# Attention softmax rework: meta-token scores, probability normalisation and transposition, and the PSUM bank split of the attention phase

A Trainium2 kernel in Tile, reviewed for correctness before it was run.

## The reference

~~~python
import jax, jax.numpy as jnp
from jax import lax
import numpy as np
D_MODEL = 1024
BATCH = 1
SEQ = 512
DEPTH = 1
DEC_BATCH = 1
DEC_SEQ = 256
PAST_LEN = 128
N_META = 16
MLA_HEADS = 8
QK_NOPE = 64
QK_ROPE = 32
V_HEAD = 64
Q_LORA = 384
KV_LORA = 256
ROPE_THETA = 10000.0
Q_BLOCK = 128
GDN_HEADS = 8
GDN_DK = 64
GDN_DV = 64
CONV_K = 4
CHUNK = 64
MLA_W = MLA_HEADS * V_HEAD
GDN_W = GDN_HEADS * GDN_DV
MIX_W = MLA_W + GDN_W
QKV_W = GDN_HEADS * (2 * GDN_DK + GDN_DV)
D_FF = 4 * D_MODEL
IN_SPLITS = (Q_LORA, KV_LORA, QK_ROPE, QKV_W, GDN_W, GDN_HEADS, GDN_HEADS, GDN_HEADS, GDN_HEADS)
N_IN = Q_LORA + KV_LORA + QK_ROPE + QKV_W + GDN_W + 4 * GDN_HEADS
DN_ALPHA = (2 * DEPTH) ** 0.25
DN_BETA = (8 * DEPTH) ** -0.25
LN_EPS = 1e-5
RMS_EPS = 1e-6
kernel_name = 'hymba_mla_bigdn_deepnorm_encoder'
def _layer_norm(x, g, b):
    xf = x.astype(jnp.float32)
    mu = jnp.mean(xf, -1, keepdims=True)
    var = jnp.mean(jnp.square(xf - mu), -1, keepdims=True)
    return ((xf - mu) * lax.rsqrt(var + LN_EPS) * g.astype(jnp.float32) + b.astype(jnp.float32)).astype(x.dtype)
def _rms_norm(x, g):
    xf = x.astype(jnp.float32)
    return (xf * lax.rsqrt(jnp.mean(xf * xf, -1, keepdims=True) + RMS_EPS) * g.astype(jnp.float32)).astype(x.dtype)
def _l2norm(x):
    return x * lax.rsqrt(jnp.sum(x * x, -1, keepdims=True) + 1e-6)
def _rope_tables(L, dtype):
    inv = ROPE_THETA ** (-jnp.arange(0, QK_ROPE, 2, dtype=jnp.float32) / QK_ROPE)
    ang = jnp.arange(L, dtype=jnp.float32)[:, None] * inv[None, :]
    return jnp.cos(ang)[:, None, :].astype(dtype), jnp.sin(ang)[:, None, :].astype(dtype)
def _rope(x, cos, sin):
    x1, x2 = jnp.split(x, 2, axis=-1)
    return jnp.concatenate([x1 * cos - x2 * sin, x2 * cos + x1 * sin], axis=-1)
def _block_attention(q, k, v):
    B, L, H, Dq = q.shape
    nblk = -(-L // Q_BLOCK)
    qp = jnp.pad(q, ((0, 0), (0, nblk * Q_BLOCK - L), (0, 0), (0, 0)))
    qb = jnp.moveaxis(qp.reshape(B, nblk, Q_BLOCK, H, Dq), 1, 0)
    scale = Dq ** -0.5
    def one(qblk):
        s = jnp.einsum('bqhd,bkhd->bhqk', qblk, k, preferred_element_type=jnp.float32) * scale
        p = jax.nn.softmax(s, axis=-1).astype(v.dtype)
        return jnp.einsum('bhqk,bkhd->bqhd', p, v)
    o = lax.map(one, qb)
    return jnp.moveaxis(o, 0, 1).reshape(B, nblk * Q_BLOCK, H, v.shape[-1])[:, :L]
def _centred_conv(x, w):
    left = (CONV_K - 1) // 2
    return lax.conv_general_dilated(x, w[:, None, :].astype(x.dtype), window_strides=(1,),
                                    padding=[(left, CONV_K - 1 - left)],
                                    dimension_numbers=('NWC', 'WIO', 'NWC'),
                                    feature_group_count=x.shape[-1])
def _gated_delta_chunked(q, k, v, g, beta):
    Bt, Lp, H, DK = q.shape
    DV = v.shape[-1]
    N = Lp // CHUNK
    def blk(t):
        return jnp.moveaxis(t.reshape((Bt, N, CHUNK, H) + t.shape[3:]), 3, 1)
    q, k, v, g, beta = blk(q) * (DK ** -0.5), blk(k), blk(v), blk(g), blk(beta)
    gc = jnp.cumsum(g, axis=-1)
    tri = jnp.tril(jnp.ones((CHUNK, CHUNK), bool))
    strict = jnp.tril(jnp.ones((CHUNK, CHUNK), bool), -1)
    decay = jnp.exp(jnp.where(tri, gc[..., :, None] - gc[..., None, :], -jnp.inf))
    kb = k * beta[..., None]
    m = jnp.where(strict, jnp.einsum('bhncd,bhnsd->bhncs', kb, k) * decay, 0.0)
    rhs = jnp.concatenate([v * beta[..., None], kb * jnp.exp(gc)[..., None]], axis=-1)
    sol = lax.linalg.triangular_solve(m + jnp.eye(CHUNK, dtype=jnp.float32), rhs, left_side=True,
                                      lower=True, unit_diagonal=True)
    u, w = sol[..., :DV], sol[..., DV:]
    attn = jnp.einsum('bhncd,bhnsd->bhncs', q, k) * decay
    qg = q * jnp.exp(gc)[..., None]
    glast = gc[..., -1]
    kdec = k * jnp.exp(glast[..., None] - gc)[..., None]
    def step(S, xs):
        qg_i, w_i, u_i, kd_i, at_i, gl_i = xs
        v_new = u_i - jnp.einsum('bhcd,bhde->bhce', w_i, S)
        o_i = jnp.einsum('bhcd,bhde->bhce', qg_i, S) + jnp.einsum('bhcs,bhse->bhce', at_i, v_new)
        S = S * jnp.exp(gl_i)[..., None, None] + jnp.einsum('bhcd,bhce->bhde', kd_i, v_new)
        return S, o_i
    xs = tuple(jnp.moveaxis(t, 2, 0) for t in (qg, w, u, kdec, attn, glast))
    S0 = jnp.zeros((Bt, H, DK, DV), jnp.float32)
    _, o = lax.scan(step, S0, xs)
    return jnp.transpose(o, (1, 0, 3, 2, 4)).reshape(Bt, Lp, H, DV)
def _gdn_branch(qkv, z, a_f, a_b, b_f, b_b, conv_w, a_log_f, a_log_b, dt_bias_f, dt_bias_b, gdn_norm_g):
    B, L, _ = qkv.shape
    f32 = jnp.float32
    qkv = jax.nn.silu(_centred_conv(qkv, conv_w)).astype(f32)
    q, k, v = jnp.split(qkv, [GDN_HEADS * GDN_DK, 2 * GDN_HEADS * GDN_DK], axis=-1)
    q = _l2norm(q.reshape(B, L, GDN_HEADS, GDN_DK))
    k = _l2norm(k.reshape(B, L, GDN_HEADS, GDN_DK))
    v = v.reshape(B, L, GDN_HEADS, GDN_DV)
    def gate(a, b, a_log, dt_bias):
        gl = -jnp.exp(a_log.astype(f32)) * jax.nn.softplus(a.astype(f32) + dt_bias.astype(f32))
        return gl, jax.nn.sigmoid(b.astype(f32))
    g_f, beta_f = gate(a_f, b_f, a_log_f, dt_bias_f)
    g_b, beta_b = gate(a_b, b_b, a_log_b, dt_bias_b)
    pad = (-N_META) % CHUNK
    def both(tf, tb):
        widths = ((0, 0), (pad, 0)) + ((0, 0),) * (tf.ndim - 2)
        return jnp.concatenate([jnp.pad(tf, widths), jnp.flip(jnp.pad(tb, widths), axis=1)], axis=0)
    o = _gated_delta_chunked(both(q, q), both(k, k), both(v, v), both(g_f, g_b), both(beta_f, beta_b))
    o = (o[:B] + jnp.flip(o[B:], axis=1))[:, pad:]
    o = o * lax.rsqrt(jnp.mean(o * o, -1, keepdims=True) + RMS_EPS) * gdn_norm_g.astype(f32)
    o = o * jax.nn.silu(z.astype(f32).reshape(B, L, GDN_HEADS, GDN_DV))
    return o.reshape(B, L, GDN_W)
def _mixer(h, cos, sin, w_in, g_cq, g_ckv, w_uq, w_uk, w_uv, conv_w, a_log_f, a_log_b,
           dt_bias_f, dt_bias_b, gdn_norm_g, w_out):
    B, L, _ = h.shape
    proj = h @ w_in
    idx = np.cumsum(IN_SPLITS)[:-1].tolist()
    c_q, c_kv, k_r, qkv, z, a_f, a_b, b_f, b_b = jnp.split(proj, idx, axis=-1)
    q = (_rms_norm(c_q, g_cq) @ w_uq).reshape(B, L, MLA_HEADS, QK_NOPE + QK_ROPE)
    q = jnp.concatenate([q[..., :QK_NOPE], _rope(q[..., QK_NOPE:], cos, sin)], axis=-1)
    c_kv = _rms_norm(c_kv, g_ckv)
    k_nope = (c_kv @ w_uk).reshape(B, L, MLA_HEADS, QK_NOPE)
    v = (c_kv @ w_uv).reshape(B, L, MLA_HEADS, V_HEAD)
    k_r = jnp.broadcast_to(_rope(k_r[:, :, None, :], cos, sin), (B, L, MLA_HEADS, QK_ROPE))
    k = jnp.concatenate([k_nope, k_r], axis=-1)
    mla_out = _block_attention(q, k, v).reshape(B, L, MLA_W)
    gdn_out = _gdn_branch(qkv, z, a_f, a_b, b_f, b_b, conv_w, a_log_f, a_log_b, dt_bias_f, dt_bias_b,
                          gdn_norm_g).astype(h.dtype)
    return jnp.concatenate([mla_out, gdn_out], axis=-1) @ w_out
def _encode(x, meta_tokens, ln_in_g, ln_in_b, w_in, g_cq, g_ckv, w_uq, w_uk, w_uv, conv_w, a_log_f, a_log_b,
            dt_bias_f, dt_bias_b, gdn_norm_g, w_out, ln1_g, ln1_b, w_ff1, w_ff2, ln2_g, ln2_b):
    B = x.shape[0]
    h = jnp.concatenate([jnp.broadcast_to(meta_tokens.astype(x.dtype)[None], (B, N_META, D_MODEL)), x], axis=1)
    h = _layer_norm(h, ln_in_g, ln_in_b)
    cos, sin = _rope_tables(h.shape[1], h.dtype)
    for l in range(DEPTH):
        mix = _mixer(h, cos, sin, w_in[l], g_cq[l], g_ckv[l], w_uq[l], w_uk[l], w_uv[l], conv_w[l],
                     a_log_f[l], a_log_b[l], dt_bias_f[l], dt_bias_b[l], gdn_norm_g[l], w_out[l])
        h = _layer_norm(DN_ALPHA * h + mix, ln1_g[l], ln1_b[l])
        ff = jnp.square(jax.nn.relu(h @ w_ff1[l])) @ w_ff2[l]
        h = _layer_norm(DN_ALPHA * h + ff, ln2_g[l], ln2_b[l])
    return h[:, N_META:]
def setup_inputs(seed: int = 0) -> dict:
    key = jax.random.key(seed)
    ks = jax.random.split(key, 32)
    f32 = jnp.float32
    def nrm(i, shape, scale):
        return jax.random.normal(ks[i], shape, f32) * scale
    def gain(i, shape):
        return 1.0 + 0.02 * jax.random.normal(ks[i], shape, f32)
    def dt_bias(i):
        dt = jnp.exp(jax.random.uniform(ks[i], (DEPTH, GDN_HEADS), f32, np.log(1e-3), np.log(1e-1)))
        return dt + jnp.log(-jnp.expm1(-dt))
    return {
        'x_prompt': nrm(0, (BATCH, SEQ, D_MODEL), 1.0),
        'x_sample': nrm(1, (DEC_BATCH, DEC_SEQ, D_MODEL), 1.0),
        'meta_tokens': nrm(2, (N_META, D_MODEL), 1.0),
        'ln_in_g': gain(3, (D_MODEL,)),
        'ln_in_b': nrm(4, (D_MODEL,), 0.02),
        'w_in': nrm(5, (DEPTH, D_MODEL, N_IN), D_MODEL ** -0.5),
        'g_cq': gain(6, (DEPTH, Q_LORA)),
        'g_ckv': gain(7, (DEPTH, KV_LORA)),
        'w_uq': nrm(8, (DEPTH, Q_LORA, MLA_HEADS * (QK_NOPE + QK_ROPE)), Q_LORA ** -0.5),
        'w_uk': nrm(9, (DEPTH, KV_LORA, MLA_HEADS * QK_NOPE), KV_LORA ** -0.5),
        'w_uv': nrm(10, (DEPTH, KV_LORA, MLA_HEADS * V_HEAD), KV_LORA ** -0.5),
        'conv_w': nrm(11, (DEPTH, CONV_K, QKV_W), CONV_K ** -0.5),
        'a_log_f': jnp.log(jax.random.uniform(ks[12], (DEPTH, GDN_HEADS), f32, 1.0, 16.0)),
        'a_log_b': jnp.log(jax.random.uniform(ks[13], (DEPTH, GDN_HEADS), f32, 1.0, 16.0)),
        'dt_bias_f': dt_bias(14),
        'dt_bias_b': dt_bias(15),
        'gdn_norm_g': gain(16, (DEPTH, GDN_DV)),
        'w_out': nrm(17, (DEPTH, MIX_W, D_MODEL), MIX_W ** -0.5 * DN_BETA),
        'ln1_g': gain(18, (DEPTH, D_MODEL)),
        'ln1_b': nrm(19, (DEPTH, D_MODEL), 0.02),
        'w_ff1': nrm(20, (DEPTH, D_MODEL, D_FF), D_MODEL ** -0.5),
        'w_ff2': nrm(21, (DEPTH, D_FF, D_MODEL), D_FF ** -0.5 * DN_BETA),
        'ln2_g': gain(22, (DEPTH, D_MODEL)),
        'ln2_b': nrm(23, (DEPTH, D_MODEL), 0.02),
    }
def reference(x_prompt, x_sample, meta_tokens, ln_in_g, ln_in_b, w_in, g_cq, g_ckv, w_uq, w_uk, w_uv, conv_w,
              a_log_f, a_log_b, dt_bias_f, dt_bias_b, gdn_norm_g, w_out, ln1_g, ln1_b, w_ff1, w_ff2, ln2_g, ln2_b):
    y_prompt = _encode(x_prompt, meta_tokens, ln_in_g, ln_in_b, w_in, g_cq, g_ckv, w_uq, w_uk, w_uv, conv_w,
                       a_log_f, a_log_b, dt_bias_f, dt_bias_b, gdn_norm_g, w_out, ln1_g, ln1_b, w_ff1, w_ff2,
                       ln2_g, ln2_b)
    y_sample = _encode(x_sample, meta_tokens, ln_in_g, ln_in_b, w_in, g_cq, g_ckv, w_uq, w_uk, w_uv, conv_w,
                       a_log_f, a_log_b, dt_bias_f, dt_bias_b, gdn_norm_g, w_out, ln1_g, ln1_b, w_ff1, w_ff2,
                       ln2_g, ln2_b)
    return (y_prompt, y_sample)
_drawn_inputs = setup_inputs
def setup_inputs(seed=0):
    import zlib
    import numpy as np
    out = dict(_drawn_inputs(seed))
    spreads = {}
    factors = {'ln_in_g': 2.747,
     'g_cq': 8.0,
     'g_ckv': 8.0,
     'a_log_b': 2.977,
     'gdn_norm_g': 8.0,
     'ln1_g': 2.772,
     'ln1_b': 2.706,
     'ln2_g': 2.819,
     'ln2_b': 2.909}
    for name, (base, spread) in spreads.items():
        noise = np.random.default_rng([zlib.crc32(name.encode()), seed]).standard_normal(out[name].shape)
        drawn = base * np.exp(spread * noise) if base else spread * noise
        out[name] = __import__('jax').numpy.asarray(drawn.astype(out[name].dtype))
    for name, factor in factors.items():
        out[name] = (out[name] * factor).astype(out[name].dtype)
    return out
~~~

## The kernel before

This version passed the check below.

Parts that the change does not touch are left out, as marked.

~~~python
from contextlib import ExitStack
import numpy as np
import concourse.bass as bass
from concourse import mybir
F32 = mybir.dt.float32
F32R = mybir.dt.float32r
AF = mybir.ActivationFunctionType
ALU = mybir.AluOpType
AX = mybir.AxisListType
PSUM = bass.MemoryType.PSUM
DRAM = bass.MemoryType.DRAM
P = 128
D = 1024
NM, NA, NB = 16, 512, 256
NT = NM + NA + NB
NR = NA + NB
KT = D // P
HT = NT // 2
HR = NR // 2
H0 = NT - HR
NCH = 14
GC = NCH * 64
NPB = 4
FF = 4096
ALPHA = 2.0 ** 0.25
LN_EPS = 1e-5
RMS_EPS = 1e-6
SCALE = 96 ** -0.5
NEG = -(2.0 ** 100)
def lay_consts():
# ... lines 31 to 33 left out
    c["J"] = np.tile(np.eye(64), (2, 1))
# ... lines 35 to 73 left out
_C, _CC = lay_consts()
def lay(inp):
# ... lines 76 to 94 left out
    cols.append(np.tile(inp["gdn_norm_g"][0], 2)[:, None])
# ... lines 96 to 114 left out
CO = dict(lng=0, lnb=8, l1g=16, l1b=24, gcq=32, gckv=35, gng=37, cw=38)
def bc(ap, axis, n):
    s = list(ap.shape)
    s.insert(axis, n)
    return ap.unsqueeze(axis).broadcast_to(s)
def body(ctx, tc, I, O):
    nc = tc.nc
    V, S, G, T = nc.vector, nc.scalar, nc.gpsimd, nc.tensor
    ld = nc.sync.dma_start
    st = nc.sync.dma_start
    NOSYNC = mybir.DependencyInfo(mybir.DependencyClass.NoSync, mybir.DependencyReason.DATA)
    banks = {}
    cut = []
    def banks_set(**bufs):
# ... lines 129 to 136 left out
        for m, b in want[n:]:
            es = ExitStack()
            banks[m] = es.enter_context(tc.tile_pool(name=f"ps_{m}", bufs=b, space=PSUM, reuse_waits="tile"))
            cut.append(((m, b), es))
    ctx.callback(lambda: banks_set())
    def bank(n="b"):
        return banks[n].tile([P, 512], F32, name=n, tag=n)
    def bankc():
        return bank("c") if "c" in banks else bank2()[:, 0, :]
    def bank2():
        return banks["d2"].tile([P, 2, 512], F32, name="d2", tag="d2")
    banks_set(b=3, c=1, d2=2)
    def pool(es, name, bufs, side="right", **kw):
        return es.enter_context(tc.tile_pool(name=name, bufs=bufs, side=side, reuse_waits="tile", **kw))
    tab = {"set": None, "pre": None, "ins": []}
    def act(out, in_, func, **kw):
        want = "silu_and_others" if func == AF.Silu else "natural_log_exp_and_others"
        if tab["set"] != want:
            p = S.preload_act_table_set(want)
            for x in tab["ins"]:
                tc.add_manual_dep(p.ins, x.ins.name, NOSYNC, reason="table set")
            tab.update(set=want, pre=p, ins=[])
        i = S.activation(out, in_, func, **kw)
        tc.add_manual_dep(i.ins, tab["pre"].ins.name, NOSYNC, reason="table set")
        tab["ins"].append(i)
        return i
    cp = ctx.enter_context(tc.tile_pool(name="cp", bufs=1, side="left"))
    cst = cp.tile([P, _C.shape[1]], F32, name="cst")
# ... lines 165 to 168 left out
    cols = cp.tile([P, 86], F32, name="cols")
    def col(n, i=0):
        return cols[:, CO[n] + i:CO[n] + i + 1]
    epsl = cp.tile([P, 1], F32, name="epsl")
    G.memset(epsl, LN_EPS)
    epsr = cp.tile([P, 1], F32, name="epsr")
    G.memset(epsr, RMS_EPS)
    stat = cp.tile([P, 7, 2], F32, name="stat")
# ... lines 177 to 179 left out
    dp = ctx.enter_context(tc.tile_pool(name="dp", bufs=1, space=DRAM))
    def moments(x, n, out, sp_):
        b6 = sp_.tile([P, 2, 6], F32, name="b6")
# ... lines 183 to 185 left out
    def norm_factors(m2, mv, sp_):
        n = m2.shape[1]
        t = sp_.tile([P, n, 2], F32, name=f"t2{n}")
# ... lines 189 to 195 left out
    def norm_stats(x, n, mv, sp_):
        m2 = sp_.tile([P, 1, 2], F32, name="m2")
        moments(x, n, m2[:, 0], sp_)
        norm_factors(m2, mv.rearrange("p (o c) -> p o c", o=1), sp_)
    krD = dp.tile([P, NT], F32, name="krD")
    KD = dp.tile([NPB, P, NT], F32, name="KD")
    VD = dp.tile([NPB, P, 6, P], F32, name="VD")
    MD = dp.tile([P, 512], F32, name="MD")
    QD = dp.tile([8, P, NR], F32, name="QD")
    zD = dp.tile([4, P, NR], F32, name="zD")
    gqp = ctx.enter_context(tc.tile_pool(name="gqp", bufs=1, side="left"))
    e1 = ExitStack()
    htp = pool(e1, "htp", 1)
    hTh = htp.tile([P, KT, NT], F32R, name="hTh")
    hTl = htp.tile([P, KT, NT], F32R, name="hTl")
    wp = pool(e1, "wp", 2)
    def load_w(ti):
        wr = wp.tile([P, KT, P], F32, name="wr")
# ... lines 214 to 218 left out
    for i in range(2):
        b = cvp.tile([P, 7, P], F32, name=f"bd{i}")
# ... lines 221 to 223 left out
    for i in range(2):
        xb = cvp.tile([P, 806], F32, name=f"xb{i}")
# ... lines 226 to 229 left out
    with ExitStack() as e0:
# ... lines 231 to 233 left out
        for t in (0, 1, 2, 3, 4, 5, 6):
            n = P if t else NM
            r0 = 0 if t == 0 else NM + (t - 1) * P
            x = xp.tile([n, D], F32, name=f"x{t}")
# ... lines 238 to 243 left out
        m2 = xp.tile([P, 7, 2], F32, name="m27")
        G.memset(m2[:, 0], 1.0)
        for s, ts in enumerate((range(4), range(4, 7))):
# ... lines 247 to 258 left out
            for k in range(KT):
# ... lines 260 to 268 left out
                full = xs.tile([P, H0], F32, name="full", bufs=4)
# ... lines 270 to 272 left out
    def proj(ti, real=False, wr=None, eng=V):
        if wr is None:
            wr = load_w(ti)
        wh = wp.tile([P, KT, P], F32R, name="wh")
        wl = wp.tile([P, KT, P], F32R, name="wl")
# ... lines 278 to 288 left out
    graw = gp.tile([P, GC], F32, name="graw")
    krt = gp.tile([64, NT], F32, name="krt")
    rk = gp.tile([64, NT], F32, name="rk")
# ... lines 292 to 304 left out
    gt = gp.tile([P, 7, 32], F32, name="gt")
    S.copy(gt, ps[:, :224].rearrange("p (t g) -> p t g", g=32))
    gv = gp.tile([P, 32], F32, name="gv")
    st(gv, I["gates"].broadcast_to([P, 32]))
    ea = gp.tile([P, 16], F32, name="ea")
    act(ea, gv[:, 0:16], AF.Exp)
    x = gp.tile([P, 7, 16], F32, name="gx")
    V.tensor_add(x, gt[:, :, 0:16], bc(gv[:, 16:32], 1, 7))
    ab = gp.tile([P, 7, 16], F32, name="ab")
# ... lines 314 to 316 left out
    den = gp.tile([P, 7, 16], F32, name="den")
# ... lines 318 to 320 left out
    r2 = gp.tile([P, 7, 16], F32, name="r2")
    V.tensor_mul(r2, ab, ab)
    pl = gp.tile([P, 7, 16], F32, name="pl")
# ... lines 324 to 331 left out
    g = gp.tile([P, 7, 16], F32, name="g")
# ... lines 333 to 338 left out
    be = gp.tile([P, 7, 16], F32, name="be")
# ... lines 340 to 343 left out
    for nm, src in (("gcT", g), ("glT", g), ("bT", be)):
        o = gqp.tile([P, 2, 7, 2, 4], F32, name=nm)
        for rho in range(2):
            ps = bank()
            rows = slice(rho * 64, rho * 64 + 64)
            for dr in range(2):
                lt = {"gcT": C("tb") if dr else C("tf"), "glT": C("bd1")[:, rho * 64:rho * 64 + 64], "bT": C("J")}[nm]
                for hp in range(2):
                    T.matmul(ps[hp * 64:hp * 64 + 64, dr * 28:dr * 28 + 28], lhsT=lt[rows, :],
                             rhs=src[rows, :, dr * 8 + 1 - hp:dr * 8 + 8:2], start=True, stop=True)
            S.copy(o[:, :, :, rho, :], ps[:, :56].rearrange("p (d t j) -> p d t j", d=2, j=4))
        gq.append(o.rearrange("p d t r j -> p d (t r) j"))
    gcT, glT, bT = gq
    nbT = gqp.tile([P, 2, NCH, 4], F32, name="nbT")
    V.tensor_scalar_mul(nbT, bT, -1.0)
    gD = dp.tile([2, 5, 56, 64], F32, name="gD")
    for i, src in enumerate((gcT[:, 0], gcT[:, 1], nbT[:, 0])):
        ps = bank()
        cj = gp.tile([P, 4, NCH], F32, name="cj")
        V.tensor_copy(cj, src.rearrange("p c j -> p j c"))
        T.transpose(ps[:56, :P], cj.rearrange("p j c -> p (j c)"), ident)
        row = gp.tile([56, P], F32, name="row", bufs=2)
        S.copy(row, ps[:56, :P])
# ... lines 367 to 370 left out
    egk = gqp.tile([P, 2, NCH, 4], F32, name="egk")
    act(egk, gcT, AF.Exp)
    ekd = gqp.tile([P, 2, NCH, 4], F32, name="ekd")
    V.tensor_sub(ekd, glT, gcT)
    act(ekd, ekd, AF.Exp)
    egl = gqp.tile([P, 2, NCH, 4], F32, name="egl")
    act(egl[0:64], glT[64:128], AF.Exp)
    act(egl[64:128], glT[0:64], AF.Exp)
    ps = bank2()
    kro = gp.tile([P, NT], F32, name="kro")
    for s, (c0, c1) in enumerate(((0, H0), (H0, NT))):
        T.matmul(ps[:, s, :c1 - c0], lhsT=C("sk")[0:64], rhs=krt[:, c0:c1], start=True, stop=True)
        S.copy(kro[:, c0:c1], ps[:, s, :c1 - c0])
    st(krD, kro)
    eg.close()
    ltp = pool(ctx, "ltp", 1, "left")
    LT = ltp.tile([P, 2, 56, 64], F32, name="LT")
    UD = dp.tile([2, NCH, P, 4, 2, 64], F32, name="UD")
    vD = dp.tile([NCH, P, 4, 2, 64], F32, name="vD")
    cnt = [0]
    def ytile():
        return cvp.tile([P, 803], F32, name="y", tag="y", bufs=3)
    def conv(ti, wi, eng=V, ceng=V):
# ... lines 394 to 396 left out
        S.copy(xb[:, 1:401], ps[:, 0, :H0])
        S.copy(xb[:, 532:548], ps[:, 0, 0:NM])
        S.copy(xb[:, 401:529], ps[:, 1, 0:128])
        S.copy(xb[:, 548:804], ps[:, 1, 128:HR])
        y = ps.rearrange("p a c -> p (a c)")[:, 0:803] if wi < 8 else ytile()
        S.mul(y, xb[:, 0:803], col("cw", wi * 4))
        for i in (1, 2, 3):
            if ceng is V:
                V.scalar_tensor_tensor(y, xb[:, i:i + 803], col("cw", wi * 4 + i), y, ALU.mult, ALU.add)
            else:
                t = ceng.tile([P, 803], F32, name="vt", bufs=2)
# ... lines 408 to 412 left out
    def silu_pad(y, ks):
        G.memset(ks[:, 0:48], 0.0)
        G.memset(ks[:, 576:624], 0.0)
        act(ks[:, 48:576], y[:, 0:528], AF.Silu)
        act(ks[:, 624:896], y[:, 531:803], AF.Silu)
        return ks
    def l2(ks, out, scale):
        sq = sp.tile([P, GC], F32, name="sq")
        if scale is None:
            G.tensor_mul(sq, ks, ks)
        else:
            V.tensor_mul(sq, ks, ks)
        k3 = ks.rearrange("p (n c) -> p n c", c=64)
        for s in range(2):
            ps = bank()
            r = ps[:, :448]
            T.matmul(r, lhsT=C("bd1"), rhs=sq[:, s * 448:(s + 1) * 448], start=True, stop=True)
            act(r, r, AF.Ln, bias=epsr)
            act(r, r, AF.Exp, scale=-0.5)
            r3 = r.rearrange("p (n c) -> p n c", c=64)
            ch = slice(s * 7, s * 7 + 7)
            if scale is not None:
                V.scalar_tensor_tensor(out[:, ch], k3[:, ch], scale, r3, ALU.mult, ALU.mult)
            else:
                V.tensor_mul(out[:, ch], k3[:, ch], r3)
    def tokens(src, kt, j, w, mk):
        for i0, n in ((0, 4), (4, 3)):
            ps = mk()
            for i in range(n):
                T.transpose(ps[:, i * P:(i + 1) * P], src[:, (i0 + i) * P:(i0 + i + 1) * P], ident)
            S.copy(kt[:, i0 * P:(i0 + n) * P], ps[:, :n * P])
        k4 = kt.rearrange("p (n h d) -> p n h d", h=2, d=64)
# ... lines 445 to 447 left out
    def vtok(j):
        y = conv(9 + j, 8 + j, eng=(V, V, V, V)[j], ceng=V)
        vs = silu_pad(y, vp.tile([P, GC], F32, name="vs", bufs=2))
        tokens(vs, vp.tile([P, GC], F32, name="vt", bufs=2), j, 1, bankc)
    def zgate(j):
        ps = proj(13 + j, real=True, eng=(G, V, G, V)[j])
        z = ytile()
        act(z[:, :NR].rearrange("p (a c) -> p a c", a=2), ps[:, :, :HR], AF.Silu)
        st(zD[j], z[:, :NR])
    for j in range(NPB):
        yk = conv(1 + 2 * j, 4 + j, eng=V if j else G)
        yq = conv(2 + 2 * j, j, eng=V if j else G)
        kq = sp.tile([P, 2, NCH, 64], F32, name="kq", bufs=2)
        ks, qs = (silu_pad(y, sp.tile([P, GC], F32, name="ks", bufs=2)) for y in (yk, yq))
        l2(ks, kq[:, 0], None)
        l2(qs, kq[:, 1], 0.125)
        tokens(kq[:, 0].rearrange("p n c -> p (n c)"), sp.tile([P, GC], F32, name="kt"), j, 0, bank)
        for half in range(2):
# ... lines 466 to 468 left out
            x3 = sp.tile([P, 5, 7, 64], F32, name="x3", bufs=2)
# ... lines 470 to 474 left out
            dc = sp.tile([P, 4, 7, 64], F32, name="dc", bufs=2)
            gc = bc(gcT[:, :, ch, j], 3, 64)
            V.tensor_sub(dc[:, 1:4:2], x3[:, 0:2], gc)
            V.tensor_sub(dc[:, 2], gc[:, 1], x3[:, 1])
            G.tensor_add(dc[:, 1:3], dc[:, 1:3], bc(bc(C("nf"), 1, 7), 1, 2))
            G.tensor_add(dc[:, 3], dc[:, 3], bc(C("nb"), 1, 7))
            act(dc[:, 1:4], dc[:, 1:4], AF.Exp)
            act(en, en, AF.Exp)
            G.tensor_mul(dc[:, 0], x3[:, 2], dc[:, 1])
            V.tensor_mul(dc[:, 2], dc[:, 2], bc(nbT[:, 1, ch, j], 2, 64))
            b = bds[half]
            S.copy(b[0:64, :, 64:128], kq[0:64, 0, ch, :])
            S.copy(b[64:128, :, 0:64], kq[64:128, 0, ch, :])
            for a, w in ((0, 4), (4, 3)):
                ps = bank()
                for i in range(w):
                    T.matmul(ps[:, i * P:(i + 1) * P], lhsT=b[:, a + i, :],
                             rhs=kq[:, :, n0 + a + i, :], start=True, stop=True)
                p4 = ps[:, :w * P].rearrange("p (n a c) -> p a n c", a=2, c=64)
                sl = slice(a, a + w)
                nj = slice((n0 + a) * 4 + j, (n0 + a + w - 1) * 4 + j + 1, 4)
                V.tensor_mul(LT[:, :, nj, :], bc(p4[:, 0], 1, 2), dc[:, 0:4:2, sl])
                ua = sp.tile([P, 2, 4, 2, 64], F32, name="ua", bufs=3)
                G.tensor_mul(ua[:, :, :w, 0, :], en[:, :, sl], bc(kq[:, 1, n0 + a:n0 + a + w, :], 1, 2))
                V.tensor_mul(ua[:, :, :w, 1, :], bc(p4[:, 1], 1, 2), dc[:, 1:4:2, sl])
                for r in range(2):
                    st(UD[r, n0 + a:n0 + a + w, :, j].rearrange("n p i c -> p n (i c)"), ua[:, r, :w].rearrange("p n i c -> p n (i c)"))
# ... lines 502 to 505 left out
    NPR = 112
    tD = dp.tile([P, 2, NCH, 4, 64], F32, name="tD")
    LTn = LT.rearrange("p d n c -> p (d n) c")
    LP = ip.tile([P, 4, 32, 32], F32, name="LP", tag="LP")
    for i0 in range(0, 64, 4):
        ps = bank()
        for i in range(4):
            T.transpose(ps[:NPR, i * P:(i + 1) * P], LTn[:, :, i0 + i], ident)
        b = i0 // 32
        V.tensor_copy(LP[:NPR, b::2, i0 % 32:i0 % 32 + 4, :].rearrange("n h i k -> n i h k"),
               ps[:NPR].rearrange("n (i h b k) -> n i h b k", i=4, h=2, b=2)[:, :, :, b, :])
    Lq = LP[:NPR]
    def inv_steps():
        for i in range(1, 31):
            r = 31 - i
            tm = ip.tile([P, 4, 240], F32, name="tm")
# ... lines 522 to 526 left out
    def lat():
        def latent(t0, n, real, width, gn):
            cuts = ((NM if real else 0, H0), (H0, NT))
            a0 = cuts[0][0]
            raw = []
            sq = ml.tile([P, NT], F32, name="lsq")
            for i in range(n):
                ps = proj(t0 + i, real=real, eng=(V, V, V, G, G)[t0 + i - 17])
                r = ml.tile([P, NT], F32, name="lr", bufs=3)
                for s, (c0, c1) in enumerate(cuts):
                    S.copy(r[:, c0:c1], ps[:, s, :c1 - c0])
                if i == 0:
                    S.activation(sq[:, a0:], r[:, a0:], AF.Square)
                else:
                    s2 = ml.tile([P, NT], F32, name="ev", bufs=2)
# ... lines 542 to 544 left out
            yield None
            for s, (c0, c1) in enumerate(cuts):
                pn = bankc()
                T.matmul(pn[:, :c1 - c0], lhsT=C("one"), rhs=sq[:, c0:c1], start=True, stop=True)
                act(sq[:, c0:c1], pn[:, :c1 - c0], AF.Ln, bias=epsr, scale=1.0 / width)
            act(sq[:, a0:], sq[:, a0:], AF.Exp, scale=-0.5)
            res = []
            for i, r in enumerate(raw):
                V.scalar_tensor_tensor(r[:, a0:], r[:, a0:], col(gn, i), sq[:, a0:], ALU.mult, ALU.mult)
                h = ml.tile([P, NT], F32R, name="lh", bufs=4)
                l = ml.tile([P, NT], F32R, name="ll", bufs=4)
                res.append((h, l))
                split(r[:, a0:], h[:, a0:], l[:, a0:], eng=V)
            yield res
        def load_u(src, n, w):
            wr = ml.tile([P, 4 * P], F32, name="ur", bufs=2)
            wh = ml.tile([P, 4 * P], F32R, name="uh", bufs=2)
            wl = ml.tile([P, 4 * P], F32R, name="ul", bufs=2)
# ... lines 563 to 565 left out
            return wh, wl
        lk, lq = latent(17, 2, False, 256, "gckv"), latent(19, 3, True, 384, "gcq")
        next(lk)
        ck = next(lk)
# ... lines 570 to 572 left out
        for j in range(NPB):
            wh, wl = load_u(I["w_uk"][:, :, j * P:(j + 1) * P], 2, P)
            ps = bank2()
            ev = ml.tile([P, NT], F32, name="ev", bufs=2)
            for s, (c0, c1) in enumerate(halves):
                for k in range(2):
                    for i, (a, b) in enumerate(((wh, ck[k][0]), (wh, ck[k][1]), (wl, ck[k][0]))):
                        T.matmul(ps[:, s, :c1 - c0], lhsT=a[:, k], rhs=b[:, c0:c1],
                                 start=(k == 0 and i == 0), stop=(k == 1 and i == 2))
                S.copy(ev[:, c0:c1], ps[:, s, :c1 - c0])
            st(KD[j], ev)
            yield
        cmh = mv_.tile([P, 2, 8, NM], F32R, name="cmh")
        cml = mv_.tile([P, 2, 8, NM], F32R, name="cml")
        for k in range(2):
            for d, s_ in ((cmh, ck[k][0]), (cml, ck[k][1])):
                V.tensor_copy(d[:, k], bc(s_[:, 0:NM].bitcast(F32), 1, 8))
        for vh in range(2):
            wh, wl = load_u(I["w_uv"][:, :, vh * 256:(vh + 1) * 256], 2, 256)
            for b0 in (0, 3, 6):
                nb = 3 if b0 < 6 else 1
                ps = bank2().rearrange("p a c -> p (a c)")
                for b in range(b0, b0 + nb):
                    cs = slice(NM + b * P, NM + (b + 1) * P)
                    for k in range(2):
                        if b < 6:
# ... lines 599 to 604 left out
                ev = ml.tile([P, NT], F32, name="ev", bufs=2)
# ... lines 606 to 615 left out
        tq = ml.tile([P, NT], F32, name="lr", bufs=3)[:, :NR]
        for o, rows in ((0, slice(64, 128)), (1, slice(0, 64))):
            ld(tq[rows], I["rope"][rows, NT + o * NR:NT + (o + 1) * NR])
        for h in range(8):
            wh, wl = load_u(I["w_uq"][:, h], 3, P)
            ps = bank2()
            ev = ml.tile([P, NT], F32, name="ev", bufs=2)
            for s in range(2):
                cs = slice(NM + s * HR, NM + (s + 1) * HR)
                for k in range(3):
                    for i, (a, b) in enumerate(((wh, cq[k][0]), (wh, cq[k][1]), (wl, cq[k][0]))):
# ... lines 627 to 644 left out
    XN = ip.tile([P, NPR, 32], F32, name="XN")
    for i0 in range(0, 32, 4):
        ps = bank()
        for i in range(4):
            T.transpose(ps[:, i * NPR:(i + 1) * NPR], Lq.rearrange("n q r c -> n (q r) c")[:, :, i0 + i], ident[:NPR, :NPR])
        S.copy(XN[:, :, i0:i0 + 4].rearrange("p n i -> p i n"), ps[:, :4 * NPR].rearrange("p (i n) -> p i n", i=4))
    XT = ip.tile([P, NPR, 32], F32, name="XT", tag="LP")
    V.transpose(XT.rearrange("p n i -> p (n i)"), XN.rearrange("p n i -> p (n i)"))
    bm = ip.tile([P, 2, 2, NCH, 4], F32, name="bm")
# ... lines 654 to 661 left out
    for n0, r in ((0, 0), (96, 1), (16, 0), (80, 1), (32, 0), (64, 1), (48, 0), (56, 1)):
        w = 8 if n0 in (48, 56) else 16
        ns = slice(n0, n0 + w)
        pg = bank()
        for n in range(w):
            for h in range(2):
                R0, R1 = slice(h * 64, h * 64 + 32), slice(h * 64 + 32, h * 64 + 64)
                T.matmul(pg[R1, n * 32:n * 32 + 32], lhsT=LTn[R0, n0 + n, 32:64], rhs=XN[R0, n0 + n, :], start=True, stop=True)
        gs = ip.tile([P, W16, 32], F32, name="gs", bufs=2)
        for h in range(2):
            R1 = slice(h * 64 + 32, h * 64 + 64)
            S.copy(gs[R1, :w], pg[R1, :w * 32].rearrange("p (n j) -> p n j", j=32))
        Xr = (XN if r else XT)[:, ns, :]
        V.tensor_mul(LTn[:, ns, 0:32], Xr, bc(bmn[:, 0, ns], 2, 32))
        if r == 1:
            for h in range(2):
                G.memset(LTn[h * 64:h * 64 + 32, ns, 32:64], 0.0)
        for h in range(2):
            rows = slice(h * 64 + 32, h * 64 + 64)
            V.tensor_mul(LTn[rows, ns, 32:64], Xr[rows], bc(bmn[rows, 1, ns], 2, 32))
        pt = bank()
        for n in range(w):
            for h in range(2):
                R0, R1 = slice(h * 64, h * 64 + 32), slice(h * 64 + 32, h * 64 + 64)
                if r == 0:
                    T.matmul(pt[R0, n * 32:n * 32 + 32], lhsT=gs[R1, n, :], rhs=XT[R1, n0 + n, :], start=True, stop=True)
                else:
                    T.matmul(pt[R1, n * 32:n * 32 + 32], lhsT=XT[R1, n0 + n, :], rhs=gs[R1, n, :], start=True, stop=True)
        for h in range(2):
            o = h * 64 + (32 if r else 0)
            R = slice(o, o + 32)
            c = 0 if r else 32
            V.tensor_mul(LTn[R, ns, c:c + 32], pt[R, :w * 32].rearrange("p (n j) -> p n j", j=32),
                         bc(bTn[R, ns], 2, 32))
        st(tD.rearrange("p d n j c -> p (d n j) c")[:, ns], LTn[:, ns])
    el2 = ExitStack()
# ... lines 698 to 703 left out
    Oa, mf = (LTf[:, i * 4 * NR:(i + 1) * 4 * NR].rearrange("p (j c) -> p j c", j=4) for i in range(2))
    Pm = LTf[:, 8 * NR:8 * NR + 6 * P].rearrange("p (t c) -> p t c", t=6)
    e6 = ExitStack()
    us = pool(e6, "us", 1)
    up = pool(e6, "up", 4)
    uz = pool(e6, "uz", 1)
    NBD = 3
    TBs, WBs = [], []
    for i in range(NBD):
        for l, nm in ((TBs, "TB"), (WBs, "WB"))[:2 if i < 2 else 1]:
            t = us.tile([P, 4, P], F32, name=f"{nm}{i}")
# ... lines 715 to 720 left out
    X = {}
    def xtile(c, h):
        return up.tile([P, 4, 64], F32, name=f"X{c}{h}", tag=f"X{c}{h}", bufs=2)
# ... lines 724 to 729 left out
    def unit_a(c, step):
# ... lines 731 to 734 left out
        TB = TBs[u % NBD]
# ... lines 736 to 738 left out
        KV = up.tile([P, 4, 2, 64], F32, name="KV")
        U = up.tile([P, 2, 4, 2, 64], F32, name="U")
        ld(KV, vD[n])
        ld(U[:, 0], UD[r, n])
        YZ = [up.tile([P, 2, 4, 64], F32, name=f"YZ{h}") for h in range(2)]
        G.tensor_mul(U[:, 1, :, 1], KV[:, :, 0], bc(ekd[:, r, n], 2, 64))
        G.tensor_mul(U[:, 1, :, 0], bc(C("J"), 1, 4), bc(egl[:, r, n], 2, 64))
        V.tensor_mul(KV[:, :, 0], KV[:, :, 0], bc(egk[:, r, n], 2, 64))
        for h in range(2):
            rows = slice(64 - h * 64, 128 - h * 64)
            S.copy(YZ[h][rows], U[rows, :, :, 1])
        ps = bank()
        for j in range(4):
            T.matmul(ps[:, j * P:(j + 1) * P], lhsT=TB[:, j], rhs=KV[:, j], start=True, stop=True)
        return u, ps, U, YZ
    def unit_b(c, step, st_):
        u, ps, U, YZ = st_
        WB = WBs[u % 2]
# ... lines 757 to 761 left out
        for h in range(2):
            rows = slice(64 - h * 64, 128 - h * 64)
            V.tensor_copy(x[h][rows], pv[rows, :, 64:128])
        pw = bank()
        for j in range(4):
            T.matmul(pw[:, j * P:(j + 1) * P], lhsT=WB[:, j], rhs=U[:, :, j, 1], start=True, stop=True)
        wv = pw.rearrange("p (j a c) -> p a j c", j=4, a=2)
        for h in range(2):
            rows = slice(h * 64, h * 64 + 64)
            V.tensor_sub(YZ[h][rows], U[rows, :, :, 0], wv[rows])
    def unit_c(c, step, st_):
        r, ns = chains[c]
        n = ns[step]
        YZ = st_[3]
        x = X[c][step]
        po = bank()
        if step < len(ns) - 1:
            xn = X[c][step + 1]
            for h in range(2):
                rows = slice(h * 64, h * 64 + 64)
                for j in range(4):
                    T.matmul(po[rows, j * 64:(j + 1) * 64], lhsT=YZ[h][:, 1, j], rhs=x[h][:, j], start=True, stop=True)
            S.copy(xn[0][0:64], po[0:64, :256].rearrange("p (j c) -> p j c", j=4))
            V.tensor_copy(xn[1][64:128], po[64:128, :256].rearrange("p (j c) -> p j c", j=4))
        if n not in (0, 9):
            for h in range(2):
                rows = slice(h * 64, h * 64 + 64)
                for j in range(4):
                    T.matmul(po[rows, 256 + j * 64:256 + (j + 1) * 64], lhsT=x[h][:, j], rhs=YZ[h][:, 0, j], start=True, stop=True)
            t0 = (n - 1) * 64 if n < 9 else NA + (n - 10) * 64
            ov = Oa[:, :, t0:t0 + 64]
            pv = po[:, 256:].rearrange("p (j c) -> p j c", j=4)
            if n in seen:
                V.tensor_add(ov, ov, pv)
            else:
                S.copy(ov, pv)
            seen.add(n)
    def finish(t):
        qs = slice(t * P, (t + 1) * P)
        z = uz.tile([P, 4, P], F32, name="zz")
        ld(z, zD[:, :, qs].rearrange("j p c -> p j c"))
        o = Oa[:, :, qs]
        sq = uz.tile([P, 4, P], F32, name="sq")
        V.tensor_mul(sq, o, o)
        ps = bank()
        p4 = ps.rearrange("p (j c) -> p j c", j=4)
        T.matmul(ps, lhsT=C("bd1"), rhs=sq.rearrange("p j c -> p (j c)"), start=True, stop=True)
        act(sq, p4, AF.Ln, bias=epsr, scale=1.0 / 64)
        act(sq, sq, AF.Exp, scale=-0.5)
        V.scalar_tensor_tensor(o, o, col("gng"), sq, ALU.mult, ALU.mult)
        V.tensor_mul(o, o, z)
    order = [(c, step) for step in range(9) for c in ("Af", "Ab", "Bf", "Bb") if step < len(chains[c][1])]
# ... lines 814 to 818 left out
        if i < len(order):
            c, step = order[i]
            if step not in X[c]:
                X[c][step] = [xtile(c, h) for h in range(2)]
            sts[i] = unit_a(c, step)
        if 1 <= i <= len(order):
            unit_b(*order[i - 1], sts[i - 1])
        if i >= 2:
            c, step = order[i - 2]
            if step < len(chains[c][1]) - 1:
                if step + 1 not in X[c]:
                    X[c][step + 1] = [xtile(c, h) for h in range(2)]
            unit_c(c, step, sts.pop(i - 2))
            n = chains[c][1][step]
            if n not in (0, 9):
                t = (n - 1) // 2 if n < 9 else 4 + (n - 10) // 2
                cnts[t] = cnts.get(t, 0) + 1
                if cnts[t] == 4:
                    finish(t)
    for _ in latg:
        pass
    e6.close()
    el2.close()
    ei.close()
    banks_set(b=3, d=2, m=1, v=1, c=1)
    rest = pool(ctx, "rest", 1, "left")
    acc = rest.tile([P, 6, D], F32, name="acc")
    e5 = ExitStack()
    kp = pool(e5, "kp", 1, "left")
    qp = pool(e5, "qp", 2, "left")
    pp = pool(e5, "pp", 1, "left")
    tp = pool(e5, "tp", 4, "left")
    sm = pool(e5, "sm", 6, "left")
    Ks, Vs = {}, {}
    def kvload(j):
        Ks[j] = [kp.tile([P, NT], F32, name="kt", bufs=4) for o in range(2)]
        for o, k in enumerate(Ks[j]):
            rc, rr = (slice(x * 64, x * 64 + 64) for x in (o, 1 - o))
            ld(k[rr], krD[rr])
            ld(k[rc], KD[j][rc])
        Vs[j] = qp.tile([P, 6, P], F32, name="vt")
        ld(Vs[j], VD[j])
    def scores(h):
        kt = Ks[h // 2][h % 2]
        q = qp.tile([P, NR], F32, name="q", bufs=3)
        ld(q, QD[h])
        res = []
        rs = sm.tile([P, 3, 6], F32, name="rs", bufs=2)
        pm = bank("m")
        for t in range(6):
            T.matmul(pm[:, t * NM:(t + 1) * NM], lhsT=q[:, t * P:(t + 1) * P], rhs=kt[:, 0:NM], start=True, stop=True)
        mm = sm.tile([P, 6], F32, name="mm", bufs=2)
        V.tensor_reduce(mm, pm[:, :6 * NM].rearrange("p (t c) -> p t c", c=NM), AX.X, ALU.max)
        for t in range(6):
            qs = slice(t * P, t * P + P)
            k0, w = (NM, NA) if t < 4 else (NM + NA, NB)
            ps = bank("d")
            T.matmul(ps[:, :w], lhsT=q[:, qs], rhs=kt[:, k0:k0 + w], start=True, stop=True)
            mx = sm.tile([P, 4], F32, name="mx")
            V.tensor_reduce(mx[:, 0:1], ps[:, :w], AX.X, ALU.max)
            V.tensor_scalar(mx[:, 0:1], mx[:, 0:1], mm[:, t:t + 1], -SCALE, ALU.max, ALU.mult)
            p = pp.tile([P, w], F32, name=f"p{w}", bufs=7 if t < 4 else 3)
            act(p, ps[:, :w], AF.Exp, scale=SCALE, bias=mx[:, 0:1], accum_out=rs[:, 0, t:t + 1])
            Pt = Pm[:, t, h * NM:(h + 1) * NM]
            act(Pt, pm[:, t * NM:(t + 1) * NM], AF.Exp, scale=SCALE, bias=mx[:, 0:1], accum_out=rs[:, 1, t:t + 1])
            res.append(p)
        V.tensor_add(rs[:, 0], rs[:, 0], rs[:, 1])
        V.reciprocal(rs[:, 2], rs[:, 0])
        for t in range(6):
            dg = sm.tile([P, P], F32, name="dg")
            V.tensor_scalar_mul(dg, ident, rs[:, 2, t:t + 1])
            res[t] = (res[t], dg)
        Pt = Pm[:, :, h * NM:(h + 1) * NM]
        V.tensor_mul(Pt, Pt, bc(rs[:, 2], 2, NM))
        return res
    def values(h, res):
        j, o = h // 2, h % 2
        rows = slice(o * 64, o * 64 + 64)
        m = P if o else 64
        for t0, ntl in ((0, 4), (4, 2)):
            nq = ntl * P
            po = bankc()
            for bi in range(ntl):
                c0 = bi * P
                ps = bank("v")
                for t in range(ntl):
                    p, dg = res[t0 + t]
                    T.matmul(ps[:, t * P:(t + 1) * P], lhsT=p[:, c0:c0 + P], rhs=dg, start=True, stop=True)
                pt = tp.tile([P, 512], F32, name="pt")
                (S.copy)(pt[:, :nq], ps[:, :nq])
                T.matmul(po[:m, :nq], lhsT=Vs[j][:, t0 + bi, :m], rhs=pt[:, :nq], start=(bi == 0), stop=(bi == ntl - 1))
            i = S.copy(mf[rows, j, t0 * P:t0 * P + nq], po[rows, :nq])
        return i
    kvload(0)
    prev = scores(0)
    after = []
    for h in range(1, 9):
        if h < 8:
            if h % 2 == 0:
                kvload(h // 2)
            nxt = scores(h)
        i = values(h - 1, prev)
        after.append(i)
        prev = nxt
        if h == 5:
            banks_set(b=1, d=2, m=1, v=3, c=1)
    pt = qp.tile([P, NR], F32, name="q", bufs=3)
    md = qp.tile([P, 512], F32, name="vt")
    ld(md, MD)
    for s in range(2):
        ps = bank("v")
        for t in range(3):
            T.transpose(ps[:, t * P:(t + 1) * P], Pm[:, s * 3 + t, :], ident)
        S.copy(pt[:, s * HR:(s + 1) * HR], ps[:, :HR])
    for j in range(NPB):
        for s in range(2):
            ps = bank("v")
            cs = slice(s * HR, (s + 1) * HR)
            T.matmul(ps[:, :HR], lhsT=md[:, j * P:(j + 1) * P], rhs=pt[:, cs], start=True, stop=True)
            V.tensor_add(mf[:, j, cs], mf[:, j, cs], ps[:, :HR])
    TO = (4, 5, 1, 2, 0, 3)
    ex = ExitStack()
    op = pool(ex, "op", 1)
    os_ = pool(ex, "os", 2)
    rbs = [os_.tile([P, D], F32, name="rb") for i in range(2)]
    for i in range(2):
        ld(rbs[i], I["rows"][i].partition_broadcast(P))
    for ti, t in enumerate(TO):
        a = acc[:, ti]
        i = ld(a, I["x"][NM + t * P:NM + (t + 1) * P, :])
        tc.add_manual_dep(i.ins, after[(0, 1, 2, 3, 4, 5)[ti]].ins.name, NOSYNC, reason="not before it is needed")
        S.activation(a, a, AF.Identity, bias=stat[:, 1 + t, 0:1], scale=stat[:, 1 + t, 1:2])
        G.tensor_mul(a, a, rbs[0])
        V.tensor_add(a, a, rbs[1])
    fq = {}
    HQ = 4
# ... lines 955 to 960 left out
    def w1_split(src):
        wh, wl = (fv.tile([P, HQ, P], F32R, name=n, bufs=9) for n in ("w1h", "w1l"))
# ... lines 963 to 973 left out
    def nbank():
        nb[0] += 1
        return bank("bw"[nb[0] % 2])
    RAW0 = 0
    def h1_full(s, k, full):
        ps = bank()
        for i in range(3):
            T.transpose(ps[:, i * P:(i + 1) * P], acc[:, s * 3 + i, k * P:(k + 1) * P], ident)
        act(full, ps[:, :HR], AF.Identity, bias=col("l1b", k), scale=col("l1g", k))
        return full
    def raw0(k):
        return LTf[:, RAW0 + k * HR:RAW0 + (k + 1) * HR]
    for half in range(2):
        wo = []
        for k in range(4):
            wr = op.tile([P, D], F32, name="wor", bufs=2)
            r0 = (1 - half) * 512 + k * P
            ld(wr, I["w_out"][r0:r0 + P, :])
            wo.append([op.tile([P, D], F32R, name=n, bufs=5) for n in ("woh", "wol")])
            split(wr, *wo[k])
        if half == 1:
            banks_set(w=4, b=4)
            e5.close()
            eh = ExitStack()
            h1p = pool(eh, "h1p", 1, "left")
            for n in ("B11", "B21"):
                fq[n] = [h1p.tile([P, HQ, HR], F32R, name=n + x) for x in "hl"]
# ... lines 1001 to 1008 left out
        for ti, t in enumerate(TO):
            qs = slice(t * P, t * P + P)
            a = acc[:, ti]
            mh, ml_ = (os_.tile([P, 4, P], F32R, name=n) for n in ("mh", "ml"))
            split(src[:, :, qs], mh, ml_)
            for s in range(2):
                cs = slice(s * 512, s * 512 + 512)
                ps = bank()
                for k in range(4):
                    for i, (x, y) in enumerate(((mh, wo[k][0]), (mh, wo[k][1]), (ml_, wo[k][0]))):
                        T.matmul(ps, lhsT=x[:, k, :], rhs=y[:, cs], start=(k == 0 and i == 0), stop=(k == 3 and i == 2))
                if half == 0:
                    V.scalar_tensor_tensor(a[:, cs], a[:, cs], ALPHA, ps, ALU.mult, ALU.add)
                else:
                    V.tensor_add(a[:, cs], a[:, cs], ps)
            if half == 1:
                mv = os_.tile([P, 2], F32, name="mv")
                norm_stats(a, P, mv, os_)
                S.activation(a, a, AF.Identity, bias=mv[:, 0:1], scale=mv[:, 1:2])
                if ti == 3:
                    for k in range(KT):
                        f = h1_full(0, k, raw0(k))
                        split(f, *(x[:, k % HQ] for x in fq["B11" if k < HQ else "B21"]))
                if ti == 5:
                    for w in ahead.values():
                        w[:] = [prod(x, n, bank("w")) for x, n in zip(w, ("B11", "B21"))]
    ex.close()
    eq = ExitStack()
    hq = pool(eq, "hq", 1)
    for n in ("T2", "T1", "T3", "B22", "T4"):
        fq[n] = [hq.tile([P, HQ, HR], F32R, name=n + x) for x in "hl"]
    fu = pool(eq, "fu", 2)
    for k in range(HQ):
        b12, b22 = (h1_full(1, k + HQ * i, fu.tile([P, HR], F32, name=n)) for i, n in enumerate(("p5s", "b22")))
        split(b22, *(x[:, k] for x in fq["B22"]))
        t1, t2 = (fu.tile([P, HR], F32, name=n) for n in ("u2", "u3"))
# ... lines 1045 to 1052 left out
    FD = dp.tile([16, P, 4, HR], F32, name="FD")
    for m in range(16):
# ... lines 1055 to 1060 left out
        sm1 = fv.tile([P, 2, HQ, P], F32, name="s12", bufs=2)
# ... lines 1062 to 1064 left out
        u2 = fu.tile([P, HR], F32, name="u2")
# ... lines 1066 to 1071 left out
        u4 = fu.tile([P, HR], F32, name="p5s")
# ... lines 1073 to 1075 left out
        u3 = fu.tile([P, HR], F32, name="u3")
# ... lines 1077 to 1094 left out
    def rows2(r):
        t = fo.tile([P, 2, D], F32, name="rb2")
# ... lines 1097 to 1099 left out
    def f_load(s, m):
        fr = fw.tile([P, 2, HR], F32, name="fr", bufs=2)
        ld(fr, FD[m, :, s::2, :])
        fh, fl = (fw.tile([P, 2, HR], F32R, name=n, bufs=3) for n in ("fh", "fl"))
        split(fr, fh, fl)
        return fh, fl
    def w2_load(n, ft):
# ... lines 1107 to 1109 left out
        wh, wl = (fw.tile([P, D], F32R, name=n, bufs=5) for n in ("w2h", "w2l"))
        return split(wr, wh, wl), wh, wl
    NL = 4
    rb2 = None
    seq = [(m, i) for m in range(16) for i in range(2)]
    for s in range(2):
        po = [[bank(x) for _ in range(2)] for x in (("w", "w", "b"), ("b", "w", "w"))[s]]
        last = []
        for n, (m, i) in enumerate(seq):
# ... lines 1119 to 1121 left out
            if s == 0 and n == 2:
                rb2 = rows2(2)
                for ti in range(6):
                    for j, fn in enumerate((V.tensor_mul, V.tensor_add)):
                        y = fn(acc[:, ti], acc[:, ti], rb2[:, j])
                        tc.add_manual_dep(y.ins, x.ins.name, NOSYNC, reason="not before it is needed")
# ... lines 1128 to 1131 left out
            for g in range(3):
# ... lines 1133 to 1139 left out
                if n == len(seq) - 1:
# ... lines 1141 to 1143 left out
                    for h in range(2):
                        cs = slice(h * 512, h * 512 + 512)
                        V.scalar_tensor_tensor(a[:, cs], a[:, cs], ALPHA, po[g][h], ALU.mult, ALU.add)
                    mv = fw.tile([P, 2], F32, name="mv")
                    dst = O["yp"][t * P:(t + 1) * P, :] if t < 4 else O["ys"][(t - 4) * P:(t - 3) * P, :]
                    norm_stats(a, P, mv, fw)
                    for h in range(2):
                        cs = slice(h * 512, h * 512 + 512)
                        S.activation(a[:, cs], a[:, cs], AF.Identity, bias=mv[:, 0:1], scale=mv[:, 1:2])
                        V.tensor_mul(a[:, cs], a[:, cs], rb2[:, 0, cs])
                        V.tensor_add(a[:, cs], a[:, cs], rb2[:, 1, cs])
# ... lines 1155 to 1157 left out
def kernel(**inputs):
# ... lines 1159 to 1163 left out
    I = {n: nc.dram_tensor(f"in_{n}", a.shape, mybir.dt.from_np(a.dtype), kind="ExternalInput").ap()
         for n, a in arrays.items()}
    O = {n: nc.dram_tensor(f"out_{n}", (r, D), F32, kind="ExternalOutput").ap() for n, r in (("yp", NA), ("ys", NB))}
    with tile.TileContext(nc, schedule_with_timeline_sim=True) as tc, ExitStack() as ctx:
        body(ctx, tc, I, O)
    r = run_bass_kernel_spmd(nc, [{f"in_{n}": a for n, a in arrays.items()}], core_ids=[0]).results[0]
    return r["out_yp"][None], r["out_ys"][None]
~~~

## The change

The change shortens the attention phase. The meta-token scores of a head are copied from PSUM to SBUF once, then exponentiated and summed for all six query tiles together, instead of one small activation per tile. The probabilities are normalised in place by the reciprocal row sum, so a plain PE transpose replaces the matmul against a per-tile diagonal. The dedicated "m" bank goes away, and its place goes to "v" at first and to "d" after head 5.

~~~diff
--- before.py
+++ after.py
@@ -839,9 +839,9 @@
         pass
     e6.close()
     el2.close()
     ei.close()
-    banks_set(b=3, d=2, m=1, v=1, c=1)
+    banks_set(b=3, d=2, v=2, c=1)
     rest = pool(ctx, "rest", 1, "left")
     acc = rest.tile([P, 6, D], F32, name="acc")
     e5 = ExitStack()
     kp = pool(e5, "kp", 1, "left")
@@ -863,33 +863,34 @@
         q = qp.tile([P, NR], F32, name="q", bufs=3)
         ld(q, QD[h])
         res = []
         rs = sm.tile([P, 3, 6], F32, name="rs", bufs=2)
-        pm = bank("m")
+        pm = bank("d")
         for t in range(6):
             T.matmul(pm[:, t * NM:(t + 1) * NM], lhsT=q[:, t * P:(t + 1) * P], rhs=kt[:, 0:NM], start=True, stop=True)
         mm = sm.tile([P, 6], F32, name="mm", bufs=2)
-        V.tensor_reduce(mm, pm[:, :6 * NM].rearrange("p (t c) -> p t c", c=NM), AX.X, ALU.max)
+        sm_ = sm.tile([P, 6, NM], F32, name="sm_", bufs=2)
+        S.copy(sm_, pm[:, :6 * NM].rearrange("p (t c) -> p t c", c=NM))
+        V.tensor_reduce(mm, sm_, AX.X, ALU.max)
+        mx = sm.tile([P, 2, 6], F32, name="mx", bufs=2)
         for t in range(6):
             qs = slice(t * P, t * P + P)
             k0, w = (NM, NA) if t < 4 else (NM + NA, NB)
             ps = bank("d")
             T.matmul(ps[:, :w], lhsT=q[:, qs], rhs=kt[:, k0:k0 + w], start=True, stop=True)
-            mx = sm.tile([P, 4], F32, name="mx")
-            V.tensor_reduce(mx[:, 0:1], ps[:, :w], AX.X, ALU.max)
-            V.tensor_scalar(mx[:, 0:1], mx[:, 0:1], mm[:, t:t + 1], -SCALE, ALU.max, ALU.mult)
-            p = pp.tile([P, w], F32, name=f"p{w}", bufs=7 if t < 4 else 3)
-            act(p, ps[:, :w], AF.Exp, scale=SCALE, bias=mx[:, 0:1], accum_out=rs[:, 0, t:t + 1])
-            Pt = Pm[:, t, h * NM:(h + 1) * NM]
-            act(Pt, pm[:, t * NM:(t + 1) * NM], AF.Exp, scale=SCALE, bias=mx[:, 0:1], accum_out=rs[:, 1, t:t + 1])
+            V.tensor_reduce(mx[:, 0, t:t + 1], ps[:, :w], AX.X, ALU.max)
+            V.tensor_scalar(mx[:, 1, t:t + 1], mx[:, 0, t:t + 1], mm[:, t:t + 1], -SCALE, ALU.max, ALU.mult)
+            p = pp.tile([P, w], F32, name=f"p{w}", bufs=8 if t < 4 else 4)
+            act(p, ps[:, :w], AF.Exp, scale=SCALE, bias=mx[:, 1, t:t + 1], accum_out=rs[:, 0, t:t + 1])
             res.append(p)
+        Pt = Pm[:, :, h * NM:(h + 1) * NM]
+        V.scalar_tensor_tensor(Pt, sm_, SCALE, bc(mx[:, 1], 2, NM), ALU.mult, ALU.add)
+        act(Pt, Pt, AF.Exp)
+        V.tensor_reduce(rs[:, 1], Pt, AX.X, ALU.add)
         V.tensor_add(rs[:, 0], rs[:, 0], rs[:, 1])
         V.reciprocal(rs[:, 2], rs[:, 0])
         for t in range(6):
-            dg = sm.tile([P, P], F32, name="dg")
-            V.tensor_scalar_mul(dg, ident, rs[:, 2, t:t + 1])
-            res[t] = (res[t], dg)
-        Pt = Pm[:, :, h * NM:(h + 1) * NM]
+            V.tensor_scalar_mul(res[t], res[t], rs[:, 2, t:t + 1])
         V.tensor_mul(Pt, Pt, bc(rs[:, 2], 2, NM))
         return res
     def values(h, res):
         j, o = h // 2, h % 2
@@ -901,10 +902,9 @@
             for bi in range(ntl):
                 c0 = bi * P
                 ps = bank("v")
                 for t in range(ntl):
-                    p, dg = res[t0 + t]
-                    T.matmul(ps[:, t * P:(t + 1) * P], lhsT=p[:, c0:c0 + P], rhs=dg, start=True, stop=True)
+                    T.transpose(ps[:, t * P:(t + 1) * P], res[t0 + t][:, c0:c0 + P], ident)
                 pt = tp.tile([P, 512], F32, name="pt")
                 (S.copy)(pt[:, :nq], ps[:, :nq])
                 T.matmul(po[:m, :nq], lhsT=Vs[j][:, t0 + bi, :m], rhs=pt[:, :nq], start=(bi == 0), stop=(bi == ntl - 1))
             i = S.copy(mf[rows, j, t0 * P:t0 * P + nq], po[rows, :nq])
@@ -920,9 +920,9 @@
         i = values(h - 1, prev)
         after.append(i)
         prev = nxt
         if h == 5:
-            banks_set(b=1, d=2, m=1, v=3, c=1)
+            banks_set(b=1, d=3, v=3, c=1)
     pt = qp.tile([P, NR], F32, name="q", bufs=3)
     md = qp.tile([P, 512], F32, name="vt")
     ld(md, MD)
     for s in range(2):
~~~

## The check

The check is the build for the chip, then a run in the instruction-level simulator with its race detector on. The run must end, and the outputs must be finite and agree with the reference within bounds. The ways it can end:

A. it passes
B. a data race: two accesses to the same memory (SBUF, PSUM or DRAM) that nothing orders, a PSUM bank conflict among them
C. a semaphore race: a wait that different increments can meet, or an increment or clear that is not ordered with a wait and can change what the wait sees
D. deadlock or hang: instructions wait on each other for ever, whether the build finds the cycle, the simulator stops, or the run times out
E. NaN or inf turns up in an output or on the way
F. wrong values: finite, but they differ from the reference by more than the check allows
G. a read of memory that was never written or still holds another tile's data, or an access out of bounds
H. the build refuses the kernel: no space, an operand or instruction that the hardware rules do not allow, or a check of the builder such as low-precision accumulation
I. the chip stops the program with an error

## The review, before the run

**PSUM budget.** `banks_set(b=3, d=2, v=2, c=1)` is 8 banks and `banks_set(b=1, d=3, v=3, c=1)` is 8. The only visible use of bank "m" is now `pm = bank("d")`. Later code asks for "b", "v", "c" and "w", and `banks_set(w=4, b=4)` had no "m" before either.

**Slot order on "d".** Per head the tag sees `pm`, then six `ps`. The old `pm` lived until the last meta `act`, which would have pinned one of two "d" slots. Now its only reader is `S.copy(sm_, ...)`, so it is freed early and both slots serve the six tiles. The copy needs one of two `sm_` slots. The one from head h-2 is freed by that head's `scalar_tensor_tensor`, which depends on nothing later.

**Slots of `p`.** Each head takes four `p512` and two `p256`. Two heads are alive at once (`scores(h)` precedes `values(h-1)`), so 8 and 4 hold them exactly. Head h+1 waits for `values(h-1)`, which needs only "v", "c", `pt` and `Vs`, so no cycle forms. `rs`, `mm`, `mx` and `sm_` have two buffers each, and their last readers are inside `scores` of the same head.

**Change of pools at h == 5.** No PSUM tile is held in Python across the call: `nxt` holds only SBUF `p` tiles. New "d" lies over old "b" and "d" banks, and new "v" over old "d" and "v". All old users come earlier in code, and the pools use `reuse_waits="tile"`, as before.

**SBUF.** `pp` grows from 7·2048+3·1024 = 17408 to 20480 bytes per partition. Removing `dg` frees 6·512 = 3072, an exact exchange. `sm_` adds 2·384 = 768 bytes, and `mx` stays at 96. Beside `op` (49152) and `os_` (about 16.7 KB), and with LT, `acc`, `kp`, `qp`, `tp`, `cp` and `gqp`, the total is about 186 KB in decimal units. The Trainium skill's page "SBUF — State Buffer" leaves about 208 KiB usable. Pools in the omitted lines are the remaining doubt.

**Shapes.** `sm_` is [P,6,16]. `bc(mx[:, 1], 2, NM)` turns [P,6] into [P,6,16], and `Pt` is Pm[:, :, 16 columns], also [P,6,16]. `V.tensor_reduce(rs[:, 1], Pt, AX.X, ALU.add)` yields [P,6]. Every `mx[:, 1, t]` is written in the loop before the wide read, and all of `rs[:, 0]` comes from the six `accum_out`. No read is uninitialised.

**Transpose.** The old product was p[:, c0:c0+P].T @ diag(r). The new one scales row q by r[q] and transposes, which gives the same [k, q] block. F32 in, F32 PSUM out and `ident` match the idiom in `tokens`. The four blocks occupy disjoint columns and none accumulates, so clearing bits over the bank does no harm.

**Ordering.** The in-place `V.tensor_scalar_mul(res[t], ...)` follows the Exp that wrote the tile and precedes the transposes. All are accesses to the same tracked tile. `Pt` goes V, S, V, V inside LT and does not overlap `mf` (3072 to 6144, with Pm starting at 6144).

**Numerics.** The meta exponent is now `sm_*SCALE + mx` on the vector engine, then Exp. ScalarE applied one fused multiply-add before. With the gains of 8 on both latents, scaled scores reach roughly 200, where an fp32 ulp is 1.5e-5. The extra rounding therefore changes a probability by about 1e-5 relative. The maximum still includes `mm`, so the argument is at most rounding above zero. The row sum uses the same `Pt` that is later scaled.

**Activation table.** The new `act(Pt, Pt, AF.Exp)` uses the set already active and is registered in `tab`.

The place that deserves the least trust is the bank hand-over at h == 5, with the SBUF total next. Neither shows a concrete failure.

Chances: A 90%, B 2%, C 0.5%, D 2.5%, E 0.5%, F 1.5%, G 1%, H 1.5%, I 0.5%.

Forecast: A.

## The result

The version passed the check. It also gave the right result on a Trainium2 chip.

## Which parts matter

Each of these was run through the same check:

- the change without its part at lines 877 to 885 (from `mx = sm.tile([P, 4], F32, name="mx")`) of the kernel before: was refused by the build ("AssertionError: In a pool, same tags must have the same bufs, align_bytes and offset, but bufs 6 != 2 or align_bytes 32 != 32 or offset None != None for mx /   line 1167, in kernel: body(ctx, tc, I, O) /   line 912, in body: prev = scores(0)")
- the change without its part at lines 905 to 924 (from `p, dg = res[t0 + t]`) of the kernel before: was refused by the build ("ValueError: too many values to unpack (expected 2) /   line 1169, in kernel: body(ctx, tc, I, O) /   line 921, in body: i = values(h - 1, prev)")

## Why

No run above reached a runtime hazard. The two partial builds stopped in Python, so what follows on ordering and numbers rests on the printed code and on the full version passing.

**Tags and return types.** The old loop asked for `mx = sm.tile([P, 4], F32, name="mx")` with the default of pool "sm", six buffers. The new statement asks for the same tag with `bufs=2`. With the old part kept, both calls meet in `scores`, and the build refused: "bufs 6 != 2". The full change has one `mx` statement, so the tag is consistent. Likewise `res[t]` is now a tile and no longer a pair. Keeping `p, dg = res[t0 + t]` gave "too many values to unpack (expected 2)". That run stopped in the first call of `values`, so it says nothing about the old `banks_set(b=1, d=2, m=1, v=3, c=1)`, which belonged to the same part.

**Bank "d".** `pm = bank("d")` now shares its tag with the six `ps` tiles of the head. Its only reader is `S.copy(sm_, ...)`, which needs nothing from those tiles. The slot is therefore free after the copy, and both slots serve the loop. Had the old per-tile `act(Pt, pm[...])` stayed, `pm` would have lived until the sixth tile's maximum was known. With two slots the loop could still advance through the other one, but a single "d" slot would have been a cycle: the first `ps` waits for the slot of the earlier `pm`, whose last reader waits for the later `ps`. Not run.

**Bank totals.** The counts are 3+2+2+1 = 8, and after head 5 they are 1+3+3+1 = 8. At the hand-over, the scores of head 5 and the values of head 4 have already been written in code. The returned `nxt` holds only SBUF tiles, and the pools use `reuse_waits="tile"`, as in the kernel before, which is taken to order old and new users. Part of `banks_set` is left out above, so the exact bank positions are inferred.

**Probability tiles.** The new counts 8 and 4 hold two whole heads (two times four and two times two). The kernel before passed with 7 and 3, so the larger counts are room for overlap and not shown to be needed. They cost 2048+1024 = 3072 bytes per partition, which the removed `dg` (six times 512) gives back.

**Numbers.** The old product was the transpose of p times a diagonal of reciprocals. The new code scales row q by `rs[:, 2, t:t + 1]` in place and then transposes, which is the same matrix up to rounding. The scaling follows the Exp that wrote the tile and precedes the transposes, all on one tracked tile.

For the meta columns, `mx[:, 1]` holds minus SCALE times the joint maximum. `V.scalar_tensor_tensor(Pt, sm_, SCALE, bc(mx[:, 1], 2, NM), ALU.mult, ALU.add)` therefore forms the old exponent with one more possible rounding.

The order of the last steps matters: `V.tensor_reduce(rs[:, 1], Pt, AX.X, ALU.add)` reads `Pt` before `V.tensor_mul(Pt, Pt, bc(rs[:, 2], 2, NM))` scales it. Summing after scaling would make the denominator depend on itself. Not run.

**Not settled.** No error size, SBUF total or schedule is shown. Which of the new counts is the least that works is not shown either.

## On a chip

This version also gave the right result on a Trainium2 chip, so for that run nothing was left open as to values. In general the ordering of PSUM users, which the check's race detector tests, must hold on the chip too. The Trainium skill's page "PSUM — Partial Sum Buffer" says that two engines in one bank and quadrant at once raise an error on the chip, with wrong reads or dropped writes.

## The review in hindsight

The forecast A was right. The deciding step was to follow each rotating buffer to its last reader: "Now its only reader is `S.copy(sm_, ...)`, so it is freed early and both slots serve the six tiles." With the two bank sums of 8, and the proof that scaling and then transposing equals the diagonal product, this answered the main deadlock and value suspicions.

There are small flaws. The review calls 8 and 4 buffers an exact fit for two heads but does not note that the kernel before passed with 7 and 3, so a shortage there would not by itself have been a deadlock.

It also says that `mx` "stays at 96" bytes. The build message names `align_bytes 32`; if slots are rounded to that, the six old 16-byte slots take 192 bytes and the two new 48-byte slots take 128. The slip is harmless.

The two places where the partial builds broke, the buffer count of a repeated tag and the shape of the items in `res`, were not given a line of their own. The full change has neither fault; reading all `sm.tile` calls named `mx`, and both ends of `res`, shows that.

## What to carry to other kernels

When a tile's buffer count changes, find every statement that uses the same tag in that pool: the build refuses two counts. When a function starts to return tiles instead of pairs, change its consumer in the same step. Check that the PSUM bank counts still add up to no more than 8 when a dedicated bank is folded into a rotating one, and find the last reader of the tile that moved.
